# A change to a kernel

A Trainium2 kernel in Tile. Each change is traced through the code before it is run; then its result is given, and at the end why.

## The inputs

From the reference program:

~~~python
D_MODEL = 1024
BATCH = 1
SEQ = 512
DEPTH = 2
D_MIX = D_MODEL
W_GROUP = D_MIX // 4
D_FF = 2816
NORM_EPS = 1e-6
GROUP_NORM_EPS = 1e-5
CONV_W = 4
GLA_HEADS = 4
GLA_DK = W_GROUP // 2
GLA_DV = W_GROUP
GLA_HK = GLA_DK // GLA_HEADS
GLA_HV = GLA_DV // GLA_HEADS
GLA_RANK = 16
GLA_GATE_NORM = 16.0
GLA_CHUNK = 64
GLA_COLS = 2 * GLA_DK + 2 * GLA_DV + GLA_RANK
LRU_WIDTH = W_GROUP
LRU_BLOCKS = 4
LRU_BS = LRU_WIDTH // LRU_BLOCKS
LRU_C = 8.0
LRU_COLS = 2 * LRU_WIDTH
RW_WIDTH = W_GROUP
RW_HEADS = 4
RW_HS = RW_WIDTH // RW_HEADS
RW_W_RANK = 16
RW_A_RANK = 16
RW_V_RANK = 8
RW_G_RANK = 32
RW_DECAY_SCALE = math.exp(-0.5)
RW_GN_EPS = 64e-5
RW_COLS = 3 * RW_WIDTH + RW_W_RANK + RW_A_RANK + RW_G_RANK
SSD_DINNER = W_GROUP
SSD_HEADDIM = 64
SSD_HEADS = SSD_DINNER // SSD_HEADDIM
SSD_GROUPS = 2
SSD_DSTATE = 128
SSD_CHUNK = 128
SSD_CONV_DIM = SSD_DINNER + 2 * SSD_GROUPS * SSD_DSTATE
SSD_COLS = SSD_DINNER + SSD_CONV_DIM + SSD_HEADS
_first_inputs = setup_inputs
~~~

The reference program's inputs, by name, type and shape:

~~~text
x: float32 [1, 512, 1024]
ffn1_norm: float32 [2, 1024]
ffn1_w_gate: float32 [2, 1024, 2816]
ffn1_w_up: float32 [2, 1024, 2816]
ffn1_w_down: float32 [2, 2816, 1024]
mix_norm: float32 [2, 1024]
w_in: float32 [2, 1024, 3156]
w_out: float32 [2, 1024, 1024]
gla_alpha_up: float32 [2, 16, 128]
gla_alpha_bias: float32 [2, 128]
gla_norm: float32 [2, 64]
lru_conv_w: float32 [2, 4, 256]
lru_conv_b: float32 [2, 256]
lru_w_a: float32 [2, 4, 64, 64]
lru_b_a: float32 [2, 256]
lru_w_x: float32 [2, 4, 64, 64]
lru_b_x: float32 [2, 256]
lru_lambda: float32 [2, 256]
rw_mu: float32 [2, 832]
rw_w0: float32 [2, 256]
rw_w2: float32 [2, 16, 256]
rw_a0: float32 [2, 256]
rw_a2: float32 [2, 16, 256]
rw_g2: float32 [2, 32, 256]
rw_v0: float32 [1, 256]
rw_v1: float32 [1, 256, 8]
rw_v2: float32 [1, 8, 256]
rw_k_k: float32 [2, 256]
rw_k_a: float32 [2, 256]
rw_r_k: float32 [2, 4, 64]
rw_gn_w: float32 [2, 256]
rw_gn_b: float32 [2, 256]
ssd_conv_w: float32 [2, 4, 768]
ssd_conv_b: float32 [2, 768]
ssd_dt_bias: float32 [2, 4]
ssd_a_log: float32 [2, 4]
ssd_d: float32 [2, 4]
ssd_norm: float32 [2, 256]
ffn2_norm: float32 [2, 1024]
ffn2_w_gate: float32 [2, 1024, 2816]
ffn2_w_up: float32 [2, 1024, 2816]
ffn2_w_down: float32 [2, 2816, 1024]
final_norm: float32 [1024]
~~~

## The kernel

This version passes the check below. Parts that the changes do not touch are left out, as marked.

~~~python
import math
from contextlib import ExitStack
import numpy as np
import concourse.bass as bass
import concourse.tile as tile
from concourse import mybir
from concourse._compat import with_exitstack
F32 = mybir.dt.float32
F16 = mybir.dt.float16
BF16 = mybir.dt.bfloat16
AF = mybir.ActivationFunctionType
ALU = mybir.AluOpType
AX = mybir.AxisListType
PSUM = bass.MemoryType.PSUM
T = 512
DM = 1024
KD = DM // 128
DFF = 2816
KF = DFF // 128
DEPTH = 2
SX = 2.0 ** -4
NSLOT = 42
NF = 3
NW = 6
NQ = 5
PACE = (
    {"order": (3, 0, 1, 2, 4, 5), "limit": 1000.0, "slack": -1500.0, "fill": 0.3, "waiting": 1, "delay": (800, 0, 0, 200, 0, 200)},
    {"order": (0, 1, 2, 4, 3, 5), "limit": 1500.0, "slack": -1500.0, "fill": 0.2, "waiting": 3, "delay": (400, 800, 200, 400, 0, 0)},
)
AHEAD = (range(8, 15), range(3, 15))
SH = 2.0 ** -6
ORDER = (0, 4, 1, 5, 2, 6, 3, 7)
NP = KF // 2
SY = 2.0 ** -6
RW_DECAY = math.exp(-0.5)
SQ2PI = math.sqrt(2.0 / math.pi)
PV = {}
# ... lines 38 to 46 left out
NPV = _n
PR = {}
# ... lines 49 to 52 left out
NPR = _n
SM = {}
# ... lines 55 to 58 left out
NSM = _n
CN = {}
# ... lines 61 to 67 left out
NCN = _n
DER = {}
# ... lines 70 to 74 left out
NDER = _n
PROJ = ("r", "k", "v", "x", "B", "C", "z", "gq", "gv", "gg", "xb", "gate")
W_OUT = ((((6, 7), ("y6_0", "y6_1")), ((0, 1), ("y0_0", "y0_1"))), (((2, 3), ("y2_0",)), ((4, 5), ("y4_0", "y4_1"))))
class Clock:
    def __init__(self):
        self.eng, self.written, self.read = {}, {}, {}
        self.busy = 0.0
    @staticmethod
    def names(aps):
        return [a.tensor.name for a in aps if hasattr(a, "tensor")]
# ... lines 85 to 99 left out
    def dma(self, out, in_):
        big = out.free_size() * 4 * 128 / 345.0
        t = self.eng.get("DMA", 0.0)
        for n in self.names((in_,)):
            t = max(t, self.written.get(n, 0.0))
        for n in self.names((out,)):
            t = max(t, self.read.get(n, 0.0))
        self.eng["DMA"] = t + big
        for n in self.names((out,)):
            self.written[n] = max(self.written.get(n, 0.0), t + big + 2200)
    def ready(self, *aps):
        return max(self.written.get(n, 0.0) for n in self.names(aps))
def const_pack():
    c = np.zeros((128, NCN), np.float32)
    def put(name, a):
        o, w = CN[name]
        c[:, o:o + w] = np.asarray(a, np.float32).reshape(128, w)
# ... lines 117 to 135 left out
def kernel_body(ctx: ExitStack, tc: tile.TileContext, xT, wffn, wmain, wdown, wsmall, pv_d, pr_d, sm_d, cn_d, outT):
    nc = tc.nc
    V, A, PE, GP = nc.vector, nc.scalar, nc.tensor, nc.gpsimd
    const = ctx.enter_context(tc.tile_pool(name="const", bufs=1))
    wp = ctx.enter_context(tc.tile_pool(name="wp", bufs=NW))
    sp = ctx.enter_context(tc.tile_pool(name="sp", bufs=NSLOT))
    sml = ctx.enter_context(tc.tile_pool(name="sml", bufs=16))
    ps = ctx.enter_context(tc.tile_pool(name="ps", bufs=8 - NF, space=PSUM))
    pf = ctx.enter_context(tc.tile_pool(name="pf", bufs=NF, space=PSUM))
    dram = ctx.enter_context(tc.tile_pool(name="dram", bufs=1, space=bass.MemoryType.DRAM))
    clk = Clock()
    stage = {}
    def enter(name, side, bufs=1):
        stage[name] = tc.tile_pool(name=name, bufs=bufs, side=side, reuse_waits="tile")
        return stage[name].__enter__()
    def leave(*names):
        for name in names:
            stage.pop(name).__exit__(None, None, None)
    def mm(out, lhsT, rhs, start=True, stop=True, free=False):
        PE.matmul(out, lhsT, rhs, start=start, stop=stop, skip_group_check=free)
        n = rhs.free_size()
        clk.run("PE", n / 2.4 if rhs.dtype != F32 else max(n / 0.6, 80), (out,), (lhsT, rhs))
    def transpose(out, in_):
        PE.transpose(out, in_, ident)
        clk.run("PE", 218, (out,), (in_,))
    def slot(name="s"):
        return sp.tile([128, 512], F32, tag="s", name=name)
    def bank(name="mx"):
        return ps.tile([128, 512], F32, tag="ps", name=name)
    def fbank(name="mx"):
        return pf.tile([128, 512], F32, tag="pf", name=name)
    def tiny(w=16, name="tiny"):
        t = sml.tile([128, 16], F32, tag="tiny", name=name)
        return t[:, 0:w]
    def TT(out, in0, in1, op):
        V.tensor_tensor(out=out, in0=in0, in1=in1, op=op)
        clk.run("V", 62 + out.free_size() / 0.96, (out,), (in0, in1))
    def STT(out, in0, scalar, in1, op0, op1):
        V.scalar_tensor_tensor(out=out, in0=in0, scalar=scalar, in1=in1, op0=op0, op1=op1)
        clk.run("V", 62 + out.free_size() / 0.96, (out,), (in0, in1, scalar))
    def TS(out, in0, s1, op0, s2=None, op1=None):
        if op1 is None:
            V.tensor_scalar(out=out, in0=in0, scalar1=s1, scalar2=None, op0=op0)
        else:
            V.tensor_scalar(out=out, in0=in0, scalar1=s1, scalar2=s2, op0=op0, op1=op1)
        clk.run("V", 62 + out.free_size() / 1.92, (out,), (in0, s1, s2))
    def vcopy(out, in_):
        V.tensor_copy(out=out, in_=in_)
        clk.run("V", 62 + out.free_size() / 1.92, (out,), (in_,))
    def reduce_sum(out, in_):
        V.tensor_reduce(out=out, in_=in_, axis=AX.X, op=ADD)
        clk.run("V", 62 + in_.free_size() / 0.96, (out,), (in_,))
    def scan(out, data0, data1):
        V.tensor_tensor_scan(out=out, data0=data0, data1=data1, initial=0.0, op0=MUL, op1=ADD)
        clk.run("V", 62 + 2 * out.free_size() / 0.96, (out,), (data0, data1))
    def ACT(out, in_, func, scale=1.0, bias=0.0):
        A.activation(out=out, in_=in_, func=func, scale=scale, bias=bias)
        clk.run("A", 190 + out.free_size() * 0.84, (out,), (in_, scale, bias))
    def acopy(out, in_):
        A.copy(out=out, in_=in_)
        clk.run("A", 190 + out.free_size() * 0.84, (out,), (in_,))
    def dma(out, in_, eng=None):
        (eng or nc.sync).dma_start(out=out, in_=in_)
        clk.dma(out, in_)
    def rsq(out, in_):
        w = in_.shape[-1]
        GP.tensor_tensor(out=out, in0=in_, in1=cn("mhalf")[:, 0:w], op=ALU.pow)
        clk.run("GP", 300 + 170 * w, (out,), (in_,))
    MUL, ADD, SUB, MIN, MAX = ALU.mult, ALU.add, ALU.subtract, ALU.min, ALU.max
    cn_t = const.tile([128, NCN], F32)
    pv_t = [const.tile([128, NPV], F32, name=f"pv{l}") for l in range(DEPTH)]
    der = [const.tile([128, NDER], F32, name=f"der{l}") for l in range(DEPTH)]
    pr_t = const.tile([128, NPR], F32)
    sm_t = const.tile([128, NSM], F32)
    ones = const.tile([128, 1], F32)
    x = [None] * KD
    x_keep = dram.tile([128, KD, T], F32)
    xh = xl = yh = yl = PL = RB = msp = inv = xfp = ext = None
    xf = [None] * 4
    vfirst = dram.tile([128, 2, T], F32)
    n_scr = [dram.tile([64, 1040], F32, name=f"n_scr{i}") for i in range(2)]
    z_scr = [dram.tile([64, 1040], F32, name=f"z_scr{i}") for i in range(2)]
    zt_scr = [dram.tile([64, 1040], F32, name=f"zt_scr{i}") for i in range(2)]
    def cn(name):
        o, w = CN[name]
        return cn_t[:, o:o + w]
    def pv(l, name, i=0, n=1):
        o, w = PV[name]
        return pv_t[l][:, o + i:o + i + n]
    def pr(name):
        o, w = PR[name]
        return pr_t[:, o:o + w]
    def sm(name):
        o, w = SM[name]
        return sm_t[:, o:o + w]
    def dv(l, name, i=0, n=None):
        o, w = DER[name]
        return der[l][:, o + i:o + i + (w if n is None else n)]
    def dv1(l, name, i):
        return dv(l, name, i, 1)
    ident = cn("ident")
    def load_small(l):
        dma(out=pr_t, in_=pr_d[l:l + 1, :].to_broadcast([128, NPR]))
        dma(out=sm_t, in_=sm_d[l])
    def log1p(out, e, w):
# ... lines 241 to 244 left out
        s2 = tiny(w, "lp_q")
# ... lines 246 to 251 left out
        TS(out, p, 2.0, MUL)
    def derive_norm(l):
        for nm, src, by in (("w1", "ffn1_norm", SX), ("w2", "mix_norm", SX), ("w3", "ffn2_norm", SX), ("m1", "ffn1_norm", -SX),
                            ("m3", "ffn2_norm", -SX)):
            TS(dv(l, nm), pv(l, src, 0, 8), by, MUL)
    def derive(l):
        TS(dv(l, "mu1"), pv(l, "mu", 0, 7), -1.0, MUL, 1.0, ADD)
        for nm, src in (("w0h", "w0"), ("a0h", "a0"), ("v0h", "v0"), ("kah", "ka"), ("bah", "lru_ba"), ("bxh", "lru_bx"),
                        ("scw", "ssd_cw"), ("scb", "ssd_cb")):
            TS(dv(l, nm), pv(l, src, 0, PV[src][1]), 0.5, MUL)
        TS(dv(l, "kah1"), dv(l, "kah"), -1.0, MUL, 1.0, ADD)
        lam = pv(l, "lru_lam", 0, 2)
        e = tiny(2, "sp_e")
        ACT(e, lam, AF.Abs)
        ACT(e, e, AF.Exp, scale=-1.0)
        l1 = tiny(2, "sp_l")
        log1p(l1, e, 2)
        m = tiny(2, "sp_m")
        TS(m, lam, -1.0, MUL, 0.0, MAX)
        TT(l1, l1, m, ADD)
        TS(dv(l, "sp4"), l1, 4.0, MUL)
        ACT(dv(l, "na"), pr("a_log"), AF.Exp)
        TS(dv(l, "na"), dv(l, "na"), -1.0, MUL)
    def parts(t, kk, cc):
        h = t.bitcast(F16)[:, 0:kk * cc].rearrange("p (k c) -> p k c", c=cc)
        lo = t.bitcast(BF16)[:, 2048:2048 + kk * cc].rearrange("p (k c) -> p k c", c=cc)
        return h, lo
    mix = [[(wsmall[l], 8, 128)] + [(wmain[l, i], 8, 256) for i in range(12)] + [(wmain[l, 12 + i], 4, 512) for i in range(4)]
           for l in range(DEPTH)]
    w_scr = {(l, n): dram.tile([128, 2, 1024], F32, name=f"w_scr{l}_{n}") for l in range(DEPTH) for n in AHEAD[l]}
    stream, stops = [], []
    for l in range(DEPTH):
        for ph in range(2):
# ... lines 285 to 290 left out
    def w_load():
        i = st["load"]
        src, kk, cc, done = stream[i]
        n = kk * cc
        t = wp.tile([128, 2048], F32, tag="w", name="w")
        if done:
            dma(out=t.rearrange("p (s f) -> p s f", s=2)[:, :, 0:n // 2], in_=src[:, :, 0:n // 2])
        else:
            dma(out=t[:, 0:n], in_=src[:, 0:n])
        raw[i] = t
        st["load"] += 1
    def w_split():
# ... lines 303 to 308 left out
        else:
            s = wp.tile([128, 2048], F32, tag="w", name="ws")
# ... lines 311 to 318 left out
    def w_fill(split, load):
        last = (stops[1:] + [len(stream)])[st["stage"]] - 1
        while st["split"] <= min(split, last):
            while st["load"] <= min(st["split"] + 1, last):
                w_load()
            w_split()
        while st["load"] <= min(load, last):
            w_load()
    def w_next(ahead=1):
        i = st["use"]
        st["use"] += 1
        w_fill(i + ahead, i + ahead + 2)
        return ready.pop(i)
    def pieces(l):
        todo = [(src[:, q:q + 512], w_scr[l, n][:, :, q // 2:q // 2 + 256]) for n, (src, kk, cc) in enumerate(mix[l])
                if (l, n) in w_scr for q in range(0, kk * cc, 512)]
        loaded = []
        for n in range(len(todo) + 2):
            if n < len(todo):
                t = slot("pw")
                dma(out=t, in_=todo[n][0])
                loaded.append(t)
            if n > 1:
                t, s = loaded.pop(0), slot("ps")
                h, lo = s.bitcast(F16)[:, 0:512], s.bitcast(BF16)[:, 512:1024]
                acopy(out=h, in_=t)
                TT(lo, t, h, SUB)
                dma(out=todo[n - 2][1], in_=s.rearrange("p (s f) -> p s f", s=2))
            yield
    acc = {}
    def prep_operand(l, wname, k):
        w = dv1(l, wname, k)
        ACT(xh[:, k, :], x[k], AF.Copy, scale=w)
        STT(xl[:, k, :], x[k], w, xh[:, k, :], MUL, SUB)
    def prep_forms(l, ph, j):
        wn, mn = (("w1", "m1"), ("w3", "m3"))[ph]
        wa, wb, mb = dv1(l, wn, j), dv1(l, wn, j + 4), dv1(l, mn, j + 4)
        t = xfp.tile([128, 1792], F32, tag=f"xf{j}", name=f"xf{j}")
        H = t.bitcast(F16)[:, 0:1792].rearrange("p (n t) -> p n t", t=256)
        L = t.bitcast(BF16)[:, 1792:3584].rearrange("p (n t) -> p n t", t=256)
        xa, xb = slot("xa"), slot("xb")
        for n, s, w in ((0, x[j][:, 0:256], wa), (1, x[j + 4][:, 0:256], wb), (2, x[j + 4][:, 256:512], mb)):
            ACT(H[:, n], s, AF.Copy, scale=w)
            STT(L[:, n], s, w, H[:, n], MUL, SUB)
        ACT(xa, x[j], AF.Copy, scale=wa)
        ACT(xb, x[j + 4], AF.Copy, scale=wb)
        f = ext.tile([128, 1024], F32, tag="q", name="f", bufs=NQ)
        F = f.rearrange("p (n t) -> p n t", t=256)
        TT(F[:, 1], xa[:, 256:512], xa[:, 0:256], SUB)
        TT(F[:, 2], xb[:, 256:512], F[:, 1], SUB)
        TT(F[:, 0], xb[:, 0:256], F[:, 2], SUB)
        TT(F[:, 3], xa[:, 256:512], xb[:, 256:512], SUB)
        acopy(out=H[:, 3:7], in_=F)
        TT(L[:, 3:7], F, H[:, 3:7], SUB)
        xf[j] = (H, L)
    def prep_sum(k):
        if k == ORDER[0]:
            acc["t"] = slot("acc")
            ACT(acc["t"], x[k], AF.Square)
        else:
            s = slot("sq")
            ACT(s, x[k], AF.Square)
            TT(acc["t"], acc["t"], s, ADD)
    def prep_k(l, what, k):
        if what == "mix":
            prep_operand(l, "w2", k)
        elif what is not None:
            if k > 3:
                prep_forms(l, what, k - 4)
            return
        prep_sum(k)
    def norm_sum(inv_scale, js=range(4)):
        a = acc["t"]
        n = len(js)
        p = bank("ns")
        for i, j in enumerate(js):
            mm(p[:, i:i + 1], a[:, j * 128:(j + 1) * 128], ones)
        ms = tiny(n, "ms")
        TS(ms, p[:, 0:n], 1.0 / DM, MUL, 1e-6, ADD)
        r = sml.tile([128, 4], F32, tag="rtm", name="rtm", bufs=2)[:, 0:n]
        rsq(r, ms)
        if inv_scale != 1.0:
            TS(r, r, inv_scale, MUL)
        return r
    def norm_spread(r, copy=True):
        b = bank("nb")
        for j in range(r.shape[-1]):
            transpose(b[:, j * 128:(j + 1) * 128], r[:, j:j + 1].to_broadcast([128, 128]))
        if not copy:
            return b
        R = slot("R")
        acopy(out=R, in_=b)
        return R
    def gemm_g(out, wh_s, wl_s, ah, al, ks, start=True, stop=True):
        n = len(ks)
        for i, (kw, ka) in enumerate(ks):
            mm(out, wh_s(kw), ah(ka), start=start and i == 0, stop=False)
            mm(out, wh_s(kw), al(ka), start=False, stop=False)
            mm(out, wl_s(kw), ah(ka), start=False, stop=stop and i == n - 1)
            yield 640
    def gemm(*a, **k):
        for _ in gemm_g(*a, **k):
            pass
    KK = [(k, k) for k in range(KD)]
    def xk_h(k):
        return xh[:, k, :]
    def xk_l(k):
        return xl[:, k, :]
    ra, rb, rc, qs, xd = {}, {}, {}, {}, {}
    def load_sums(s, n):
        t = wp.tile([128, 2048], F32, tag="w", name="rb")
        dma(out=t, in_=wffn[s, n, :, 0:2048])
        nc.gpsimd.dma_start(out=t, in_=wffn[s, n, :, 3072:5120], accum_op=ADD)
        rb[n] = t
    def load_blocks(s, n):
        t = wp.tile([128, 2048], F32, tag="w", name="ra")
        dma(out=t[:, 0:1024], in_=wffn[s, n, :, 1024:2048])
        c = ext.tile([128, 1024], F32, tag="rc", name="rc", bufs=2)
        dma(out=c, in_=wffn[s, n, :, 3072:4096])
        dma(out=t[:, 1024:2048], in_=wffn[s, n, :, 2048:3072])
        ra[n], rc[n] = t, c
    def form(n, name, steps=1):
        src = {"a21": lambda: rb[n][:, 0:1024], "a11": lambda: ra[n][:, 0:1024], "a12": lambda: ra[n][:, 1024:2048], "a22": lambda: rc[n],
               "s1": lambda: rb[n][:, 0:1024], "s3": lambda: rb[n][:, 1024:2048],
               "s2": lambda: ra[n][:, 0:1024], "s4": lambda: ra[n][:, 1024:2048]}[name]()
        if name == "s2":
            TT(src, src, rb[n][:, 0:1024], ADD)
        if name == "s4":
            TT(src, src, ra[n][:, 0:1024], ADD)
        t = ext.tile([128, 1024], F32, tag="q", name="q", bufs=NQ)
        h, lo = t.bitcast(F16)[:, 0:1024], t.bitcast(BF16)[:, 1024:2048]
        for a in range(0, 1024, 1024 // steps):
            b = a + 1024 // steps
            acopy(out=h[:, a:b], in_=src[:, a:b])
            TT(lo[:, a:b], src[:, a:b], h[:, a:b], SUB)
        qs[n, name] = (h.rearrange("p (k c) -> p k c", c=256), lo.rearrange("p (k c) -> p k c", c=256))
    def product(p, n, name, xi, start=True):
        h, lo = qs.pop((n, name))
        for j in range(4):
            X, Y = xf[j]
            for g in range(2):
                o, c = p[:, g * 256:(g + 1) * 256], slice(g * 128, (g + 1) * 128)
                mm(o, h[:, j, c], X[:, xi], start=start and j == 0 and g == 0, stop=False, free=True)
                mm(o, h[:, j, c], Y[:, xi], start=False, stop=False, free=True)
                mm(o, lo[:, j, c], X[:, xi], start=False, stop=j == 3 and g == 1, free=True)
    def pre_ffn(s, step):
        if step == 0:
            load_blocks(s, 0)
            load_sums(s, 0)
        else:
            form(0, "a11")
            form(0, "a22")
    def prep_direct(k):
        w = dv1(0, "w1", k)
        t = slot("xd")
        h, lo = t.bitcast(F16)[:, 0:512], t.bitcast(BF16)[:, 512:1024]
        ACT(h, x[k], AF.Copy, scale=w)
        STT(lo, x[k], w, h, MUL, SUB)
        xd[k] = (h, lo)
    def direct(i, a, b):
        p = [fbank("g"), bank("u")]
        for k in range(KD):
            h, lo = qs[0, (a, b)[k // 4]]
            X, Y = xd[k]
            for g in range(2):
                c = slice(g * 128, (g + 1) * 128)
                mm(p[g], h[:, k % 4, c], X, start=k == 0, stop=False)
                mm(p[g], h[:, k % 4, c], Y, start=False, stop=False)
                mm(p[g], lo[:, k % 4, c], X, start=False, stop=k == KD - 1)
        return p
    def ffn(l, ph, what, mid=None, keep=False, side=None, ahead=0):
        nonlocal xh, xl, ext, xfp
        s = 2 * l + ph
        side = side or iter(())
        hh, hl, late = [None] * KF, [None] * KF, {}
        R = r = None
        A, B, C, D, E, M1, U2, U3, S = {}, {}, {}, {}, {}, {}, {}, {}, {}
        def gu(t):
            return t.rearrange("p (g t) -> p g t", g=2)
        def quarter(n, i, t):
            return S[n].rearrange("p (i g t) -> p i g t", i=2, g=2)[:, i, :, t * 256:(t + 1) * 256]
        def part(n, i, g):
            o = i * 1024 + g * 512
            return S[n][:, o:o + 512]
        def scale_gate(n, i):
            TT(part(n, i, 0), part(n, i, 0), R, MUL)
        def split_h(f, t):
            hs = slot("h")
            hh[f] = hs.bitcast(F16)[:, 0:512]
            hl[f] = hs.bitcast(BF16)[:, 512:1024]
            acopy(out=hh[f], in_=t)
            TT(hl[f], t, hh[f], SUB)
        def activate(n, i, now):
            th = slot("th")
            ACT(th, part(n, i, 0), AF.Silu)
            t = slot("hf")
            STT(t, th, SH, part(n, i, 1), MUL, MUL)
            if now:
                split_h(2 * n + i, t)
            else:
                late[2 * n + i] = t
        def finish12(n):
            STT(quarter(n, 0, 1), gu(E.pop(n)), -1.0, gu(U2.pop(n)), MUL, SUB)
            scale_gate(n, 0)
        def sums(ks):
            for k in ks:
                prep_sum(k)
        for n in range(NP):
            last = n == NP - 1
            if n == 0 and s == 0:
                load_sums(s, 1)
                load_blocks(s, 1)
                S[0] = wp.tile([128, 2048], F32, tag="w", name="S")
                pp = [direct(0, "a11", "a12")]
                form(0, "a21")
                form(0, "a22")
                for j in range(4):
                    prep_forms(0, 0, j)
                pp.append(direct(1, "a21", "a22"))
                form(1, "a11")
                load_sums(s, 2)
                form(1, "a22")
                sums(ORDER)
                for i in range(2):
                    for g in range(2):
                        acopy(out=part(0, i, g), in_=pp[i][g])
                r = norm_sum(1.0 / SX)
                continue
            if n == 1 and s == 0:
                R = norm_spread(r)
            A[n] = fbank("A")
            product(A[n], n, "a11", 0)
            if n - 1 in E:
                TT(quarter(n - 1, 1, 1), gu(U3.pop(n - 1)), gu(E[n - 1]), ADD)
                form(n - 1, "s4")
            if n == 0:
                load_sums(s, 1)
            if not last:
                load_blocks(s, n + 1)
            else:
                w_fill(stops[s] - 1, stops[s] + 1)
            D[n] = fbank("D")
            product(D[n], n, "a22", 3)
            M1[n] = slot("m1")
            acopy(out=M1[n], in_=A[n])
            if n > 0:
                scale_gate(n - 1, 1)
                activate(n - 1, 1, False)
            form(n, "a12")
            if n - 1 in E:
                product(E[n - 1], n - 1, "s4", 2, start=False)
            form(n, "s2")
            product(A[n], n, "a12", 1, start=False)
            form(n, "s3")
            if n - 1 in E:
                finish12(n - 1)
            elif n > 0:
                scale_gate(n - 1, 0)
            if n == 0:
                sums(ORDER[0:4])
            B[n] = bank("B")
            product(B[n], n, "s2", 5)
            S[n] = wp.tile([128, 2048], F32, tag="w", name="S")
            acopy(out=quarter(n, 0, 0), in_=gu(A.pop(n)))
            form(n, "s1")
            if n > 0:
                activate(n - 1, 0, True)
                S.pop(n - 1)
            if n == 0:
                sums(ORDER[4:8])
                r = norm_sum(1.0 / SX)
            if n == 2 and mid is not None:
                mid()
            C[n] = bank("C")
            product(C[n], n, "s3", 6)
            U2[n] = slot("u2")
            TT(U2[n], B.pop(n), M1.pop(n), SUB)
            if n + 2 < NP:
                load_sums(s, n + 2)
            elif not last:
                st["stage"] = s
                w_fill(stops[s] - 1, stops[s])
            if not last:
                form(n + 1, "a11")
            else:
                w_fill(stops[s], stops[s] + 1)
            E[n] = bank("E")
            product(E[n], n, "s1", 4)
            if n == 0:
                R = norm_spread(r)
            U3[n] = slot("u3")
            TT(U3[n], U2[n], C.pop(n), ADD)
            TT(quarter(n, 1, 0), gu(U3[n]), gu(D.pop(n)), ADD)
            if not last:
                form(n + 1, "a22")
            else:
                form(n, "s4")
        n = NP - 1
        TT(quarter(n, 1, 1), gu(U3.pop(n)), gu(E[n]), ADD)
        product(E[n], n, "s4", 2, start=False)
        if what == "mix":
            leave("xfp")
            xhp = enter("xhp", "left")
            xh = xhp.tile([128, KD, T], F16, name="xh")
            xl = xhp.tile([128, KD, T], BF16, name="xl")
        def late_split(k0, k1):
            for f in sorted(late):
                if k0 <= f < k1:
                    split_h(f, late.pop(f))
        def tail():
            finish12(NP - 1)
            scale_gate(NP - 1, 1)
            activate(NP - 1, 0, True)
            activate(NP - 1, 1, True)
            S.clear()
        def half(p, q, wt, c=slice(0, T)):
            wh, wl = wt
            gemm(p, lambda k: wh[:, k, :], lambda k: wl[:, k, :], lambda k: hh[k][:, c], lambda k: hl[k][:, c],
                 [(k, 11 * q + k) for k in range(11)], start=q == 0, stop=q == 1)
        def add(m, p, c=slice(0, T)):
            t = slot("dx")
            STT(t[:, c], p, 0.5 / SH, R[:, c], MUL, MUL)
            TT(x[m][:, c], x[m][:, c], t[:, c], ADD)
        for i, m in enumerate(ORDER[:KD if what is not None else KD - 1]):
            p = (fbank if i % 2 else bank)("d")
            for q in range(2):
                if i == 0:
                    late_split(11 * q, 11 * q + 11)
                half(p, q, w_next())
                if i == 0 and q == 0:
                    tail()
                if i:
                    for _ in range(2 + ahead * q):
                        next(side, None)
            add(m, p)
            if type(what) is int and i in (4, 6):
                pre_ffn(s + 1, 0 if i == 4 else 1)
            prep_k(l + ph, what, m)
            if keep:
                dma(out=x_keep[:, m, :], in_=x[m])
                x[m] = None
        if what is not None:
            return
        m = ORDER[-1]
        w = [w_next(), w_next()]
        for b in range(2):
            c = slice(b * 256, (b + 1) * 256)
            p = (fbank if b else bank)("d")
            for q in range(2):
                half(p[:, 0:256], q, w[q], c)
            add(m, p[:, 0:256], c)
            sq = slot("sq")
            ACT(sq[:, c], x[m][:, c], AF.Square)
            TT(acc["t"][:, c], acc["t"][:, c], sq[:, c], ADD)
            N = norm_spread(norm_sum(1.0, (2 * b, 2 * b + 1)), copy=False)
            for k in range(0, KD, 2):
# ... lines 675 to 678 left out
    def put_y(kt, src, c0, n, scale=SY):
        d = yh[:, kt, c0:c0 + n]
        ACT(d, src, AF.Copy, scale=scale)
        STT(yl[:, kt, c0:c0 + n], src, scale, d, MUL, SUB)
    def y_from_tokens(kt0, y3, t0):
        for i in range(2):
            p = bank("yt")
            for b in range(2):
                transpose(p[:, b * 128:(b + 1) * 128], y3[:, b, i * 128:(i + 1) * 128])
            put_y(kt0 + i, p[:, 0:256], t0, 256)
    def conv4(src, wcol, bcol):
        o = slot("cv")
        ACT(o, src, AF.Identity, scale=wcol(3), bias=bcol)
        for s in (1, 2, 3):
            STT(o[:, s:T], src[:, 0:T - s], wcol(3 - s), o[:, s:T], MUL, ADD)
        return o
    def proj_stream(l, have):
        def fm(wh, wl, half):
            p = fbank("pj")
            c0 = half * 128
            yield from gemm_g(p, lambda k: wh[:, k, c0:c0 + 128], lambda k: wl[:, k, c0:c0 + 128], xk_h, xk_l, KK)
            return p
        def evac(p, name):
            s = slot(name)
            TT(s, p, R, MUL)
            have[name] = s
            have["waiting"].add(name)
# ... lines 706 to 731 left out
        R = norm_spread(r)
# ... lines 733 to 744 left out
    def need(have, *names):
        while any(n not in have for n in names):
            yield None
        for n in names:
            have.get("waiting", set()).discard(n)
        return [have[n] for n in names]
    HC = 0.5 * RW_DECAY
    def par(ap):
        return ap.rearrange("p (a b t) -> p a b t", b=2, t=64)
    def rw_shift(s, l, i, name):
        o = slot(name)
        ACT(o, s, AF.Copy, scale=dv1(l, "mu1", i))
        STT(o[:, 1:T], s[:, 0:T - 1], pv(l, "mu", i), o[:, 1:T], MUL, ADD)
        return o
    def rwkv_prep(l, have, out):
# ... lines 760 to 768 left out
        W = []
# ... lines 770 to 774 left out
        for i in range(2):
# ... lines 776 to 778 left out
            S = slot("S")
            scan(S, cn("cmask"), lw)
            E = slot("E")
# ... lines 782 to 811 left out
        BK, AR, WC = [], [], []
        for i in range(2):
# ... lines 814 to 829 left out
            for hf in range(2):
                u = slice(2 * hf, 2 * hf + 2)
                for q in range(2):
                    AV = ARi[hf].rearrange("p (a b s t) -> p a b s t", a=2, b=2, s=2)[:, :, 1 - q]
                    BV = BKi[hf].rearrange("p (a b s t) -> p a b s t", a=2, b=2, s=2)[:, :, q]
# ... lines 835 to 846 left out
        for i in range(2):
            STT(r[i], r[i], pv(l, "rk", i), k[i], MUL, MUL)
            wc = sml.tile([128, 8], F32, tag=f"wc{i}", name=f"wc{i}", bufs=2)
# ... lines 850 to 855 left out
        bt = sml.tile([128, 16], F32, tag="bon", name="bon", bufs=2)
# ... lines 857 to 886 left out
    def rwkv_half(l, hf, have, out):
# ... lines 888 to 892 left out
        BK = [t.rearrange("p (c s) -> p c s", c=4) for t in BKs]
        AR = [t.rearrange("p (a b s) -> p a b s", a=2, b=2) for t in ARs]
        def kr(c):
            return slice(0, 64) if c % 2 == 0 else slice(64, 128)
        def br(c):
            return slice(64, 128) if c % 2 == 0 else slice(0, 64)
        def ac(c):
            return c % 2
        def bc8(ap):
            return ap.unsqueeze(1).to_broadcast([128, 8, 64])
        def g3(t):
            return t.rearrange("p (g k) -> p g k", k=64)
        MSt = msp.tile([128, 4, 4, 2, 64], F32, tag="ms", name="ms", bufs=2)
        MS = [MSt[:, h] for h in range(4)]
# ... lines 907 to 920 left out
        nb = inv.tile([64, 16, 16], F32, tag="nb", name="nb", bufs=2)
        dma(out=nb, in_=bass.AP(scr, 0, blocks))
        GA = [slot("ga").rearrange("p (h s) -> p h s", h=4) for _ in range(2)]
        VQ2 = [slot("vq").rearrange("p (b f) -> p b f", b=2) for _ in range(2)]
        VQ = [VQ2[c // 2][:, c % 2, :] for c in range(4)]
        BT = []
# ... lines 927 to 963 left out
        zb = inv.tile([64, 16, 16], F32, tag="zb", name="zb", bufs=2)
        GP.tensor_copy(out=zb.rearrange("p i j -> p (i j)"), in_=cn("eye16")[0:64, :])
        for j in range(15, 0, -1):
# ... lines 967 to 970 left out
            tp = inv.tile([64, 16, 16], F32, tag="tp", name="tp", bufs=1)[:, 0:j, 0:16 - j]
            TT(tp, nb[:, 0:j, j:j + 1].to_broadcast([64, j, 16 - j]), zb[:, j:j + 1, j:16].to_broadcast([64, j, 16 - j]), MUL)
            TT(zb[:, 0:j, j:16], zb[:, 0:j, j:16], tp, ADD)
        dma(out=bass.AP(zs, 0, blocks), in_=zb)
        ztb = inv.tile([64, 16, 16], F32, tag="ztb", name="ztb", bufs=2)
        vcopy(out=ztb, in_=zb.rearrange("p i j -> p j i"))
        dma(out=bass.AP(zts, 0, blocks), in_=ztb)
# ... lines 978 to 983 left out
        HA = [(h, a) for h in range(4) for a in range(2)]
# ... lines 985 to 1017 left out
        H = slot("hh").rearrange("p (i c t) -> p i c t", i=2, c=4)
# ... lines 1019 to 1052 left out
        if hf == 0:
            S0 = inv.tile([128, 2, 128], F32, tag="sts", name="sts", bufs=8)
# ... lines 1055 to 1058 left out
        STS = [S0]
        for c in range(4):
# ... lines 1061 to 1063 left out
            Sn = inv.tile([128, 2, 128], F32, tag="sts", name="sts", bufs=8)
# ... lines 1065 to 1115 left out
    def ssd(l, have):
# ... lines 1117 to 1125 left out
        ACT(e, e, AF.Exp, scale=-1.0)
        l1 = tiny(16, "l1")
        log1p(l1, e, 16)
        dt = sml.tile([128, 16], F32, tag="dt", name="dt", bufs=2)
# ... lines 1130 to 1136 left out
        cs = sml.tile([128, 16], F32, tag="cs", name="cs", bufs=2)
        vcopy(out=cs, in_=p[:, 0:16])
        ncs = sml.tile([128, 16], F32, tag="ncs", name="ncs", bufs=2)
        TS(ncs, p[:, 0:16], -1.0, MUL)
        ecs = sml.tile([128, 16], F32, tag="ecs", name="ecs", bufs=2)
        ACT(ecs, cs, AF.Exp)
        yield (cs,)
        def convolved(nm, t):
            s, = yield from need(have, nm)
            del have[nm]
            o = conv4(s, lambda k: dv1(l, "scw", k * 6 + t), dv1(l, "scb", t))
            ACT(s, o, AF.Tanh)
            STT(s, s, 1.0, o, ADD, MUL)
            return s
# ... lines 1151 to 1159 left out
        for c2 in range(2):
            Ls = []
            tot = tiny(8, "tot")
            for b in range(2):
# ... lines 1164 to 1168 left out
                L = slot("L")
# ... lines 1170 to 1178 left out
            dtot = sml.tile([128, 8], F32, tag="dtot", name="dtot", bufs=2)
# ... lines 1180 to 1275 left out
    def gla(l, have):
# ... lines 1277 to 1282 left out
        ACT(e, e, AF.Exp, scale=-1.0)
# ... lines 1284 to 1290 left out
        ACT(Eb, b, AF.Exp, scale=1.0 / 16)
        b3 = b.rearrange("p (c t) -> p c t", t=64)
        kd = slot("kd")
        ACT(kd, b, AF.Exp, scale=-1.0 / 16)
        ke = slot("ke")
        TT(ke.rearrange("p (c t) -> p c t", t=64), b3[:, :, 63:64].to_broadcast([128, 8, 64]), b3, SUB)
        ACT(ke, ke, AF.Exp, scale=1.0 / 16)
# ... lines 1298 to 1304 left out
        eb = sml.tile([128, 8], F32, tag="eb", name="eb", bufs=2)
# ... lines 1306 to 1311 left out
        acopy(out=kt, in_=p)
# ... lines 1313 to 1322 left out
        S = slot("S").rearrange("p (c k) -> p c k", k=64)
# ... lines 1324 to 1327 left out
        for c2 in range(2):
            QM, SC = [], []
# ... lines 1330 to 1423 left out
    def mixers(l):
# ... lines 1425 to 1427 left out
        PL = mxp.tile([128, 4, 2, 128], F32, name="PL")
        RB = mxp.tile([128, 4, 2, 128], F32, name="RB")
        msp = inv = mxp
        GP.memset(PL, 0.0)
        GP.memset(RB, 0.0)
        y = [wp.tile([128, 2048], F32, tag="w", name=f"y{i}") for i in range(2)]
        yh = y[0].bitcast(F16).rearrange("p (k t) -> p k t", t=T)
        yl = y[1].bitcast(BF16).rearrange("p (k t) -> p k t", t=T)
        have, out = {"waiting": set()}, {"go0": True}
        def tail():
            yield from proj_stream(l, have)
            for kh, groups in enumerate(W_OUT):
                for mh in range(2):
                    wh, wl = w_next()
                    for i in range(4):
                        m = ORDER[4 * mh + i]
                        p = fbank("wo")
                        if kh == 0 and m == 0:
                            for n in range(KD):
                                x[n] = slot("x")
                                dma(out=x[n], in_=x_keep[:, n, :])
                        for n, (kts, keys) in enumerate(groups):
                            yield from need(have, *keys)
                            yield from gemm_g(p, lambda k: wh[:, k, i * 128:(i + 1) * 128], lambda k: wl[:, k, i * 128:(i + 1) * 128],
                                              lambda k: yh[:, k, :], lambda k: yl[:, k, :], [(2 * n + a, kt) for a, kt in enumerate(kts)],
                                              start=n == 0, stop=n == 1)
                        STT(x[m], p, 1.0 / SY, x[m], MUL, ADD)
                        if kh == 0:
                            continue
                        if m == 0:
                            open_ffn()
                            pre_ffn(2 * l + 1, 0)
                        if mh == 1 and i == 2:
                            pre_ffn(2 * l + 1, 1)
                        prep_k(l, 1, m)
        streams = [rwkv_prep(l, have, out), rwkv_half(l, 0, have, out), rwkv_half(l, 1, have, out),
# ... lines 1464 to 1467 left out
        fill = tail()
        fill_alive = True
        debt, busy = 0.0, clk.busy
        while alive or fill_alive:
# ... lines 1472 to 1474 left out
            for n in alive:
                if ready[n] is not None and ready[n] <= now + pace["slack"] and not (late and n > 2):
                    first = n
                    break
            best = min((n for n in alive if ready[n] is not None), key=lambda n: ready[n], default=None)
            moved = False
            if (first is None or (debt > 640 and len(have["waiting"]) < pace["waiting"])) and fill_alive:
                c = next(fill, "end")
                fill_alive = c != "end"
                moved = c is not None
# ... lines 1485 to 1497 left out
            for n in alive:
                if ready[n] is None and moved:
                    ready[n] = now
    def open_ffn():
        nonlocal ext, xfp
        if "mxp" in stage:
            leave("mxp", "xhp")
        xfp = enter("xfp", "left")
        ext = enter("ext", "right")
    open_ffn()
    dma(out=pv_t[0], in_=pv_d[0])
    a0 = wp.tile([128, 2048], F32, tag="w", name="ra")
    b0 = wp.tile([128, 2048], F32, tag="w", name="rb")
# ... lines 1511 to 1513 left out
        dma(out=x[k], in_=xT[:, k, :])
# ... lines 1515 to 1519 left out
    dma(out=b0[:, 0:1024], in_=wffn[0, 0, :, 0:1024])
    dma(out=b0[:, 1024:2048], in_=wffn[0, 0, :, 3072:4096])
    V.memset(ones, 1.0)
    derive_norm(0)
    prep_direct(0)
    form(0, "a11", 4)
    for k in range(1, 4):
        prep_direct(k)
    form(0, "a12")
    for k in range(4, KD):
        prep_direct(k)
    dma(out=cn_t, in_=cn_d)
    def mid1():
        dma(out=pv_t[1], in_=pv_d[1])
        load_small(0)
        zz = slot("zero")
        V.memset(zz, 0.0)
        for t in z_scr + zt_scr:
            for o in range(0, 520, 512):
                n = min(512, 520 - o)
                dma(out=bass.AP(t.tensor, o, [[520, 128], [1, n]]), in_=zz[:, 0:n])
        derive(0)
    split_ahead = [pieces(l) for l in range(DEPTH)]
    for l in range(DEPTH):
        ffn(l, 0, "mix", mid1 if l == 0 else None, keep=True, side=split_ahead[l], ahead=1)
        mixers(l)
        def mid2():
            load_small(l + 1)
            derive_norm(l + 1)
            derive(l + 1)
        ffn(l, 1, 0 if l + 1 < DEPTH else None, mid2 if l + 1 < DEPTH else None,
            side=split_ahead[l + 1] if l + 1 < DEPTH else None)
    leave("ext", "xfp")
OFF = {"gq": 0, "gv": 256, "gg": 512, "stem": 768, "xb": 784, "gate": 1040, "r": 1296, "k": 1552, "v": 1808,
       "s": 2064, "z": 2128, "x": 2384, "B": 2640, "C": 2896, "dt": 3152}
def lay_out(inp):
    f = {k: np.asarray(v) for k, v in inp.items()}
    L = DEPTH
    def kmaj(w):
        return w.reshape(w.shape[0] // 128, 128, w.shape[1]).transpose(1, 0, 2)
# ... lines 1560 to 1566 left out
    for l in range(L):
        for ph in range(2):
            g = kmaj(f[f"ffn{ph + 1}_w_gate"][l])
            u = kmaj(f[f"ffn{ph + 1}_w_up"][l])
            for n in range(NP):
                for b, (k, i) in enumerate(((0, 1), (0, 0), (4, 0), (4, 1), (0, 1))):
                    c = slice((2 * n + i) * 128, (2 * n + i + 1) * 128)
                    wffn[2 * l + ph, n, :, b, :, 0] = g[:, k:k + 4, c]
                    wffn[2 * l + ph, n, :, b, :, 1] = u[:, k:k + 4, c]
            d = kmaj(f[f"ffn{ph + 1}_w_down"][l])
# ... lines 1577 to 1584 left out
        for kh, groups in enumerate(W_OUT):
# ... lines 1586 to 1592 left out
        def put(name, a):
            o, w = PV[name]
            pvv[l, :, o:o + w] = a.reshape(-1, 128).T
# ... lines 1596 to 1639 left out
def kernel(**inputs):
# ... lines 1641 to 1644 left out
    for name, a in lay_out(inputs).items():
        arrays[f"in_{name}_dram"] = a
        args.append(nc.dram_tensor(f"in_{name}_dram", a.shape, mybir.dt.from_np(a.dtype), kind="ExternalInput").ap())
    out = nc.dram_tensor("out_0_dram", (128, KD, T), F32, kind="ExternalOutput").ap()
# ... lines 1649 to 1654 left out
~~~

## The check

Each version is built for the chip and then run in the instruction-level simulator with its race detector on. The run must end, and the outputs must be finite and agree with the reference within bounds. A version can fail by a data race, a semaphore race, a deadlock, NaN or inf, wrong values, a read of memory that it has not written, or a refusal by the build. The simulator fills memory that was never written with NaN and refuses most reads of bytes that still belong to an earlier tile. Tile gives a tile its slot at its first write; tiles of one tag take their slots in the order in which the code first writes them, while other ready work may be reordered; a deadlock over slots is found when the kernel is built.

## Change 1, to the kernel above

~~~diff
--- before.py
+++ after.py
@@ -27,7 +27,7 @@
     {"order": (3, 0, 1, 2, 4, 5), "limit": 1000.0, "slack": -1500.0, "fill": 0.3, "waiting": 1, "delay": (800, 0, 0, 200, 0, 200)},
     {"order": (0, 1, 2, 4, 3, 5), "limit": 1500.0, "slack": -1500.0, "fill": 0.2, "waiting": 3, "delay": (400, 800, 200, 400, 0, 0)},
 )
-AHEAD = (range(8, 15), range(3, 15))
+AHEAD = (range(3, 15), range(3, 15))
 SH = 2.0 ** -6
 ORDER = (0, 4, 1, 5, 2, 6, 3, 7)
 NP = KF // 2
@@ -371,14 +371,17 @@
         acopy(out=H[:, 3:7], in_=F)
         TT(L[:, 3:7], F, H[:, 3:7], SUB)
         xf[j] = (H, L)
-    def prep_sum(k):
+    def prep_sum(k, pool=False):
         if k == ORDER[0]:
             acc["t"] = slot("acc")
             ACT(acc["t"], x[k], AF.Square)
         else:
             s = slot("sq")
             ACT(s, x[k], AF.Square)
-            TT(acc["t"], acc["t"], s, ADD)
+            if pool:
+                GP.tensor_tensor(out=acc["t"], in0=acc["t"], in1=s, op=ADD)
+            else:
+                TT(acc["t"], acc["t"], s, ADD)
     def prep_k(l, what, k):
         if what == "mix":
             prep_operand(l, "w2", k)
@@ -486,13 +489,14 @@
                 mm(p[g], h[:, k % 4, c], Y, start=False, stop=False)
                 mm(p[g], lo[:, k % 4, c], X, start=False, stop=k == KD - 1)
         return p
-    def ffn(l, ph, what, mid=None, keep=False, side=None, ahead=0):
+    def ffn(l, ph, what, mid=None, mid2=None, keep=False, side=None, ahead=0):
         nonlocal xh, xl, ext, xfp
         s = 2 * l + ph
         side = side or iter(())
         hh, hl, late = [None] * KF, [None] * KF, {}
         R = r = None
-        A, B, C, D, E, M1, U2, U3, S = {}, {}, {}, {}, {}, {}, {}, {}, {}
+        A, E, S = {}, {}, {}
+        B = C = D = None
         def gu(t):
             return t.rearrange("p (g t) -> p g t", g=2)
         def quarter(n, i, t):
@@ -518,11 +522,11 @@
             else:
                 late[2 * n + i] = t
         def finish12(n):
-            STT(quarter(n, 0, 1), gu(E.pop(n)), -1.0, gu(U2.pop(n)), MUL, SUB)
+            STT(quarter(n, 0, 1), gu(E.pop(n)), -1.0, gu(B[n % 2]), MUL, SUB)
             scale_gate(n, 0)
         def sums(ks):
             for k in ks:
-                prep_sum(k)
+                prep_sum(k, pool=True)
         for n in range(NP):
             last = n == NP - 1
             if n == 0 and s == 0:
@@ -546,76 +550,81 @@
                 continue
             if n == 1 and s == 0:
                 R = norm_spread(r)
+            if n == 0:
+                load_sums(s, 1)
             A[n] = fbank("A")
+            if B is None:
+                B, C, D = [bank("B"), bank("B")], bank("C"), bank("D")
+                h, X = qs[n, "a11"][0], xf[0][0]
+                for t in (*B, C, D):
+                    mm(t, h[:, 0, 0:128], X[:, 0:2].rearrange("p n t -> p (n t)"))
             product(A[n], n, "a11", 0)
             if n - 1 in E:
-                TT(quarter(n - 1, 1, 1), gu(U3.pop(n - 1)), gu(E[n - 1]), ADD)
-                form(n - 1, "s4")
-            if n == 0:
-                load_sums(s, 1)
+                acopy(out=quarter(n - 1, 1, 0), in_=gu(D))
+                TT(quarter(n - 1, 1, 1), gu(C), gu(E[n - 1]), ADD)
+            form(n, "s2")
             if not last:
                 load_blocks(s, n + 1)
             else:
                 w_fill(stops[s] - 1, stops[s] + 1)
-            D[n] = fbank("D")
-            product(D[n], n, "a22", 3)
-            M1[n] = slot("m1")
-            acopy(out=M1[n], in_=A[n])
+            if n - 1 in E:
+                product(E[n - 1], n - 1, "s4", 2, start=False)
+            ACT(B[n % 2], A[n], AF.Copy, scale=-1.0)
             if n > 0:
                 scale_gate(n - 1, 1)
-                activate(n - 1, 1, False)
             form(n, "a12")
-            if n - 1 in E:
-                product(E[n - 1], n - 1, "s4", 2, start=False)
-            form(n, "s2")
-            product(A[n], n, "a12", 1, start=False)
+            product(B[n % 2], n, "s2", 5, start=False)
             form(n, "s3")
             if n - 1 in E:
                 finish12(n - 1)
             elif n > 0:
                 scale_gate(n - 1, 0)
-            if n == 0:
+            if n > 0:
+                activate(n - 1, 1, False)
+            else:
                 sums(ORDER[0:4])
-            B[n] = bank("B")
-            product(B[n], n, "s2", 5)
-            S[n] = wp.tile([128, 2048], F32, tag="w", name="S")
-            acopy(out=quarter(n, 0, 0), in_=gu(A.pop(n)))
+            product(A[n], n, "a12", 1, start=False)
+            acopy(out=C, in_=B[n % 2])
             form(n, "s1")
             if n > 0:
                 activate(n - 1, 0, True)
                 S.pop(n - 1)
-            if n == 0:
+            else:
                 sums(ORDER[4:8])
                 r = norm_sum(1.0 / SX)
-            if n == 2 and mid is not None:
+            if n == 6 and mid is not None:
                 mid()
-            C[n] = bank("C")
-            product(C[n], n, "s3", 6)
-            U2[n] = slot("u2")
-            TT(U2[n], B.pop(n), M1.pop(n), SUB)
+            product(C, n, "s3", 6, start=False)
+            S[n] = wp.tile([128, 2048], F32, tag="w", name="S")
+            acopy(out=quarter(n, 0, 0), in_=gu(A.pop(n)))
+            form(n, "a22")
             if n + 2 < NP:
                 load_sums(s, n + 2)
             elif not last:
                 st["stage"] = s
                 w_fill(stops[s] - 1, stops[s])
+            if n > 0 and ahead:
+                next(side, None)
+            E[n] = fbank("E")
+            product(E[n], n, "s1", 4)
+            acopy(out=D, in_=C)
+            if n == 0:
+                R = norm_spread(r)
             if not last:
                 form(n + 1, "a11")
+                if n > 0 and ahead > 1:
+                    next(side, None)
+            else:
+                form(n, "s4")
+            product(D, n, "a22", 3, start=False)
+            if not last:
+                form(n, "s4")
             else:
                 w_fill(stops[s], stops[s] + 1)
-            E[n] = bank("E")
-            product(E[n], n, "s1", 4)
-            if n == 0:
-                R = norm_spread(r)
-            U3[n] = slot("u3")
-            TT(U3[n], U2[n], C.pop(n), ADD)
-            TT(quarter(n, 1, 0), gu(U3[n]), gu(D.pop(n)), ADD)
-            if not last:
-                form(n + 1, "a22")
-            else:
-                form(n, "s4")
         n = NP - 1
-        TT(quarter(n, 1, 1), gu(U3.pop(n)), gu(E[n]), ADD)
+        TT(quarter(n, 1, 1), gu(C), gu(E[n]), ADD)
         product(E[n], n, "s4", 2, start=False)
+        acopy(out=quarter(n, 1, 0), in_=gu(D))
         if what == "mix":
             leave("xfp")
             xhp = enter("xhp", "left")
@@ -648,8 +657,10 @@
                 if i == 0 and q == 0:
                     tail()
                 if i:
-                    for _ in range(2 + ahead * q):
+                    for _ in range(2):
                         next(side, None)
+                if i == 2 and q == 0 and mid2 is not None:
+                    mid2()
             add(m, p)
             if type(what) is int and i in (4, 6):
                 pre_ffn(s + 1, 0 if i == 4 else 1)
@@ -1448,16 +1459,16 @@
                                 dma(out=x[n], in_=x_keep[:, n, :])
                         for n, (kts, keys) in enumerate(groups):
                             yield from need(have, *keys)
+                            if kh == 1 and m == 0 and n == 1:
+                                open_ffn()
+                                pre_ffn(2 * l + 1, 0)
                             yield from gemm_g(p, lambda k: wh[:, k, i * 128:(i + 1) * 128], lambda k: wl[:, k, i * 128:(i + 1) * 128],
                                               lambda k: yh[:, k, :], lambda k: yl[:, k, :], [(2 * n + a, kt) for a, kt in enumerate(kts)],
                                               start=n == 0, stop=n == 1)
                         STT(x[m], p, 1.0 / SY, x[m], MUL, ADD)
                         if kh == 0:
                             continue
-                        if m == 0:
-                            open_ffn()
-                            pre_ffn(2 * l + 1, 0)
-                        if mh == 1 and i == 2:
+                        if mh == 0 and i == 3:
                             pre_ffn(2 * l + 1, 1)
                         prep_k(l, 1, m)
         streams = [rwkv_prep(l, have, out), rwkv_half(l, 0, have, out), rwkv_half(l, 1, have, out),
@@ -1529,8 +1540,7 @@
     for k in range(4, KD):
         prep_direct(k)
     dma(out=cn_t, in_=cn_d)
-    def mid1():
-        dma(out=pv_t[1], in_=pv_d[1])
+    def small0():
         load_small(0)
         zz = slot("zero")
         V.memset(zz, 0.0)
@@ -1538,17 +1548,16 @@
             for o in range(0, 520, 512):
                 n = min(512, 520 - o)
                 dma(out=bass.AP(t.tensor, o, [[520, 128], [1, n]]), in_=zz[:, 0:n])
-        derive(0)
+    def norms1():
+        dma(out=pv_t[1], in_=pv_d[1])
+        derive_norm(1)
     split_ahead = [pieces(l) for l in range(DEPTH)]
-    for l in range(DEPTH):
-        ffn(l, 0, "mix", mid1 if l == 0 else None, keep=True, side=split_ahead[l], ahead=1)
-        mixers(l)
-        def mid2():
-            load_small(l + 1)
-            derive_norm(l + 1)
-            derive(l + 1)
-        ffn(l, 1, 0 if l + 1 < DEPTH else None, mid2 if l + 1 < DEPTH else None,
-            side=split_ahead[l + 1] if l + 1 < DEPTH else None)
+    ffn(0, 0, "mix", small0, lambda: derive(0), keep=True, side=split_ahead[0], ahead=2)
+    mixers(0)
+    ffn(0, 1, 0, norms1, side=split_ahead[1])
+    ffn(1, 0, "mix", lambda: load_small(1), lambda: derive(1), keep=True, side=split_ahead[1], ahead=1)
+    mixers(1)
+    ffn(1, 1, None)
     leave("ext", "xfp")
 OFF = {"gq": 0, "gv": 256, "gg": 512, "stem": 768, "xb": 784, "gate": 1040, "r": 1296, "k": 1552, "v": 1808,
        "s": 2064, "z": 2128, "x": 2384, "B": 2640, "C": 2896, "dt": 3152}
~~~

### Trace

1. The diff, in order.
 - `AHEAD[0]` grows from `range(8, 15)` to `range(3, 15)`: more `w_scr{l}_{n}` DRAM tiles, more work for `pieces(0)`.
 - `prep_sum` gains `pool`, an add on GpSimd over `acc` and `sq` slots (tag "s").
 - `ffn` gains `mid2`; the dicts for B, C, D, M1, U2, U3 become four long-lived `ps` banks.
 - `finish12` reads `B[n % 2]`; `sums` uses `pool=True`.
 - The product loop is reordered. ACT seeds B, C and D, the matmuls use `start=False`, E moves to `pf`, and two `next(side, None)` calls appear.
 - The down loop calls `next` twice per half instead of `2 + ahead * q` times, and calls `mid2` at `i == 2`.
 - In `mixers`, `open_ffn` and `pre_ffn` come earlier.
 - `mid1`/`mid2` become `small0`, `norms1` and lambdas; the layer loop is unrolled.

2. `pieces(0)` under the new `AHEAD`. The list `mix[0]` has index 0 for `wsmall`, 1 to 12 for (8, 256) and 13 to 16 for (4, 512). Indices 3 to 14 are in `w_scr`: twelve tensors of 2048 columns, cut by `range(0, kk * cc, 512)` into 4 pieces each, so `len(todo)` is 48. The generator runs `for n in range(len(todo) + 2)`, 50 bodies with one `yield` each. Body n stores `todo[n - 2]`. All 48 stores therefore need 50 calls of `next`.

3. Who calls `next` on `split_ahead[0]`? Only `ffn(0, 0, "mix", small0, ..., side=split_ahead[0], ahead=2)`; the later calls pass `split_ahead[1]` or nothing.
 - At s = 0, trip n = 0 ends in `continue`, so it makes no call.
 - Trips n = 1 to 10 reach `if n > 0 and ahead: next(side, None)`: 10 calls.
 - Trips n = 1 to 9 reach `if n > 0 and ahead > 1`, which stands under `if not last`: 9 calls.
 - In the down loop `what` is "mix", so i runs 0 to 7. For i = 1 to 7, q = 0 and 1, `for _ in range(2)` makes 7 * 2 * 2 = 28 calls.
 The sum is 10 + 9 + 28 = 47.

4. With 47 calls, bodies 0 to 46 run. The last store is `todo[44]`, the first quarter of index 14 (indices 3 to 13 take pieces 0 to 43). Pieces 45, 46 and 47, which are `w_scr0_14[:, :, 256:1024]`, are never stored.
 As a check on the counting method, the old code needed 28 + 2 = 30 calls for layer 0 and made 7 * (2 + 3) = 35. For layer 1 the need is 50; the new calls are 28 in `ffn(0, 1)` plus 10 + 28 in `ffn(1, 0)`, 66 in all. Only layer 0 falls short.

5. Is the missing part read? `w_load` with `done` set copies `src[:, :, 0:n // 2]`; for n = 2048 that is all 1024 columns of each half. Index 14 is the second of the four output-projection tiles, taken by `wh, wl = w_next()` in `tail` at kh = 0, mh = 1. The lines that fill `stream` (285 to 290) are left out, but the shape in `w_load` is that of `w_scr`. No printed line drains the generator after `ffn(0, 0)`. The read then meets DRAM bytes that nothing wrote, and `wh`/`wl` feed the matmuls into the residual of layer 0.

6. Seeded accumulation. `mm(t, h[:, 0, 0:128], X[:, 0:2]...)` writes 512 columns of each of the four banks with start set. The PSUM page of the Trainium skill says that a matmul sets the written bits of its columns and that ScalarE writes leave them alone, so each `start=False` product adds onto the seed. B holds -A plus s2, C holds B plus s3, and D holds C plus a22, which match the old U2, U3 and the old quarter sum. `qs[n, "a11"]` exists there: from `pre_ffn` at n = 0, or from `form(1, "a11")` at s = 0.

7. Banks: `ps` has 5, of which B, B, C and D hold 4 and one is left for `ns` and `nb`, used one after the other. `pf` has 3 and holds A[n], E[n-1] and E[n] at most. The first down bank is the fifth of `ps`; the tail then frees B. No cycle shows.

8. Operands. `TT(quarter(n - 1, 1, 1), gu(C), gu(E[n - 1]), ADD)` and `STT(..., gu(E.pop(n)), -1.0, gu(B[n % 2]), MUL, SUB)` each take both tensor inputs from PSUM. Before, one of the two was an SBUF slot (U3, U2). The PSUM page of the Trainium skill states that VectorE may take at most one tensor input from PSUM, and that a second is read as zeros without an error. That is a second real fault on the chip, giving wrong sums. Whether this builder or simulator enforces it does not follow from the printed lines.

9. Tag "q", 5 slots: forms come in the order s2, a12, s3, s1, a22, a11(n+1), s4(n), and the products consume in that same order. `pre_ffn` still forms "a22" for block 0, and the loop forms it again; the first copy has no reader and frees its slot. `rc[0]` is still held then, as the loop's form reads it.

10. Tag "w", 6 slots: at `load_sums(s, n + 2)` the live tiles are ra[n], rb[n+1], ra[n+1] and S[n], plus the new one, 5. In trip 10, ra, rb, S[9], two `w` tiles and S[10] make 6, and rb[10] and S[9] free before the split that follows. `form(n, "s4")` reads `ra[n]` after its s2 and a12 forms, as it must.

11. Remaining moves. GpSimd adds two SBUF slots, which is legal. `norms1` loads `pv_t[1]` at n = 6 of `ffn(0, 1)`, before `prep_forms(1, ...)` reads the derived weights. `small0` loads `pr_t` before `derive(0)` at i = 2. `open_ffn` now runs after `need` has returned all the y keys; whether a stream still uses `mxp` after its last key is in left-out lines, and is not guessed.

12. Weighing. Step 4 holds on every schedule: three of 48 pieces are never stored, and the whole tile is loaded in layer 0's mixer. The two-PSUM inputs come earlier in time, but the skill gives them no error, and wrong sums would be seen only in the final comparison; a builder refusal is the main alternative. NaN from the same bytes is the other way in which the shortfall could be reported. The forecast is a read of `w_scr0_14` bytes that were never written.

Verdict before the run: it reads memory that it has not written, or goes out of bounds (chance of passing: 6 in 100).

### Result

The version was refused by the build.

~~~text
AssertionError: tensor_tensor: in0 and in1 cannot both be in PSUM; an instruction reads at most one non-scalar input from PSUM (copy one to SBUF first)
  line 1659, in kernel: kernel_body(tc, *args, out)
  line 1555, in kernel_body: ffn(0, 0, "mix", small0, lambda: derive(0), keep=True, side=split_ahead[0], ahead=2)
  line 564, in ffn: TT(quarter(n - 1, 1, 1), gu(C), gu(E[n - 1]), ADD)
  line 171, in TT: V.tensor_tensor(out=out, in0=in0, in1=in1, op=op)
~~~

## Why change 1 failed

Another version passed the same check. Against the failing version:

~~~diff
--- before.py
+++ after.py
@@ -522,7 +522,7 @@
             else:
                 late[2 * n + i] = t
         def finish12(n):
-            STT(quarter(n, 0, 1), gu(E.pop(n)), -1.0, gu(B[n % 2]), MUL, SUB)
+            STT(quarter(n, 0, 1), gu(B[n % 2]), -1.0, gu(E.pop(n)), MUL, SUB)
             scale_gate(n, 0)
         def sums(ks):
             for k in ks:
@@ -568,7 +568,7 @@
             else:
                 w_fill(stops[s] - 1, stops[s] + 1)
             if n - 1 in E:
-                product(E[n - 1], n - 1, "s4", 2, start=False)
+                product(B[(n - 1) % 2], n - 1, "s4", 2, start=False)
             ACT(B[n % 2], A[n], AF.Copy, scale=-1.0)
             if n > 0:
                 scale_gate(n - 1, 1)
@@ -605,8 +605,8 @@
                 w_fill(stops[s] - 1, stops[s])
             if n > 0 and ahead:
                 next(side, None)
-            E[n] = fbank("E")
-            product(E[n], n, "s1", 4)
+            m5 = fbank("E")
+            product(m5, n, "s1", 4)
             acopy(out=D, in_=C)
             if n == 0:
                 R = norm_spread(r)
@@ -617,13 +617,15 @@
             else:
                 form(n, "s4")
             product(D, n, "a22", 3, start=False)
+            E[n] = slot("m5")
+            acopy(out=E[n], in_=m5)
             if not last:
                 form(n, "s4")
             else:
                 w_fill(stops[s], stops[s] + 1)
         n = NP - 1
         TT(quarter(n, 1, 1), gu(C), gu(E[n]), ADD)
-        product(E[n], n, "s4", 2, start=False)
+        product(B[n % 2], n, "s4", 2, start=False)
         acopy(out=quarter(n, 1, 0), in_=gu(D))
         if what == "mix":
             leave("xfp")
@@ -657,7 +659,7 @@
                 if i == 0 and q == 0:
                     tail()
                 if i:
-                    for _ in range(2):
+                    for _ in range(2 + (keep and q)):
                         next(side, None)
                 if i == 2 and q == 0 and mid2 is not None:
                     mid2()
~~~

The deciding rule stands in the message: "an instruction reads at most one non-scalar input from PSUM". The PSUM page states the same limit for VectorE.

In the failing version `C` comes from `bank("C")`, and `E[n]` comes from `fbank("E")`; both pools have `space=PSUM`. `TT(quarter(n - 1, 1, 1), gu(C), gu(E[n - 1]), ADD)` therefore takes both tensor inputs from PSUM. In `ffn(0, 0, ...)` trip 0 ends in `continue`, so `E[1]` is the first entry and the assertion fires in trip 2. `finish12`, with `E` and `B[n % 2]`, breaks the same rule later in that trip.

The passing kernel kept the other input in SBUF: `U3[n] = slot("u3")` and `U2[n] = slot("u2")`.

The repair accumulates s1 in `m5`, copies it with `acopy(out=E[n], in_=m5)` into `slot("m5")`, and so leaves one PSUM input in each instruction. Since `E` is now in SBUF, the s4 product goes to `B[(n - 1) % 2]`, or to `B[n % 2]` after the loop. B then holds U2 plus s4, so -B - E equals the old -E - U2 up to rounding. This is a cure.

On a chip. The build refuses this version, so no program exists and nothing reaches a chip.

The trace in hindsight. Step 8 found the exact instruction and the rule. Step 12 went wrong: it ranked this fault below the missing stores because "the skill gives them no error". A silent result on the chip was taken to mean a silent build, and "a builder refusal is the main alternative" was left as second choice. A build precedes every run, so an operand-placement violation should have been ranked first; the removed `slot("u2")` and `slot("u3")` had kept one input of each instruction in SBUF.

The count in steps 2 to 4 holds: 10 + 9 + 28 = 47 calls against 50, with pieces 45, 46 and 47 unstored. Its effect was not run. The passing version lacks that fault: `2 + (keep and q)` adds 7 calls, giving 54.

Step 10 counts S[9] beside S[10], but `S.pop(n - 1)` and the last read of S[9] precede `S[n] = wp.tile(...)`. It also counts rb[10] there, whose last read, in `form(n, "s1")`, comes before that line too.

To carry over. When a change replaces an SBUF intermediate by a PSUM accumulator, check the memory of both tensor inputs of every VectorE instruction that reads it. Two from PSUM are refused by this build, which comes before any fault that only a run can show.
